# A change to a kernel

A Trainium2 kernel in raw Bass. Each change is traced through the code before it is run; then its result is given, and at the end why.

## The inputs

From the reference program:

~~~python
D_MODEL = 1024
BATCH = 1
SEQ = 512
DEPTH = 1
HEAD_DIM = 64
D_MIX = D_MODEL
N_FOX = (3 * D_MIX // 8) // HEAD_DIM
N_MOBA = (3 * D_MIX // 8) // HEAD_DIM
D_FOX = N_FOX * HEAD_DIM
D_MOBA = N_MOBA * HEAD_DIM
D_LRU = D_MIX - D_FOX - D_MOBA
LRU_GROUP = HEAD_DIM
N_LRU_GROUPS = D_LRU // LRU_GROUP
N_OUT_HEADS = D_MIX // HEAD_DIM
Q_BLOCK = 128
MOBA_BLOCK = 256
MOBA_TOPK = 3
MOBA_Q_CHUNK = 64
CONV_WIDTH = 4
LRU_C = 8.0
D_FF = -(-8 * D_MODEL // (3 * 256)) * 256
ALPHA = (2 * DEPTH) ** 0.25
BETA = (8 * DEPTH) ** -0.25
LN_EPS = 1e-5
RMS_EPS = 1e-6
NEG = -1e30
IN_SIZES = [D_FOX, D_FOX, D_FOX, N_FOX,
            D_MOBA, D_MOBA, D_MOBA,
            D_LRU, D_LRU]
N_IN = sum(IN_SIZES)
IN_SPLITS = [int(s) for s in np.cumsum(IN_SIZES)[:-1]]
kernel_name = "hymba_fox_moba_rglru_deepnorm"
~~~

The reference program's inputs, by name, type and shape:

~~~text
x: float32 [1, 512, 1024]
w_in: float32 [1, 1024, 2822]
b_fgate: float32 [1, 6]
conv_w: float32 [1, 4, 256]
conv_b: float32 [1, 256]
w_rgate: float32 [1, 4, 64, 64]
b_rgate: float32 [1, 256]
w_igate: float32 [1, 4, 64, 64]
b_igate: float32 [1, 256]
lru_lambda: float32 [1, 256]
out_norm_g: float32 [1, 1024]
w_out: float32 [1, 1024, 1024]
ln1_g: float32 [1, 1024]
ln1_b: float32 [1, 1024]
w_ffn_gate: float32 [1, 1024, 2816]
w_ffn_up: float32 [1, 1024, 2816]
w_ffn_down: float32 [1, 2816, 1024]
ln2_g: float32 [1, 1024]
ln2_b: float32 [1, 1024]
~~~

## The kernel

This version passes the check below. Parts that the changes do not touch are left out, as marked.

~~~python
import math
from contextlib import ExitStack
import concourse.bass as bass
from concourse import mybir
def hymba_layer(nc, x, w_in, b_fgate, conv_w, conv_b, w_rgate, b_rgate, w_igate, b_igate, lru_lambda,
                out_norm_g, w_out, ln1_g, ln1_b, w_ffn_gate, w_ffn_up, w_ffn_down, ln2_g, ln2_b, out):
    F32 = mybir.dt.float32
    F32R = mybir.dt.float32r
    ALU = mybir.AluOpType
    ACT = mybir.ActivationFunctionType
    P = 128
    _, S, D = x.shape
    DC = D // P
    ST = S // P
    NFOX = b_fgate.shape[1]
    DH = w_rgate.shape[2]
    DLRU = conv_b.shape[1]
    DFOX = NFOX * DH
    DMOBA = D - DLRU - DFOX
    F = w_ffn_gate.shape[2]
    FT = F // P
    CW = conv_w.shape[1]
    H2 = S
    PAIRS = (DFOX + DMOBA) // P
    FOXP = DFOX // P
    MOBAP = DMOBA // P
    LT = DLRU // P
    YT = D // P
    ALPHA = 2 ** 0.25
    SCALE = 1.0 / math.sqrt(DH)
    BIG = 1e30
    LRU_C = 8.0
    LN_EPS = 1e-5
    RMS_EPS = 1e-6
    BN = 512
    C_FQ, C_FK, C_FV, C_FF = 0, DFOX, 2 * DFOX, 3 * DFOX
    C_MQ = C_FF + NFOX
    C_MK = C_MQ + DMOBA
    C_MV = C_MK + DMOBA
    C_LX = C_MV + DMOBA
    C_LG = C_LX + DLRU
    U_FF = 2 * LT
    U_QKV = U_FF + 1
    U_OUT = U_QKV + 3 * PAIRS
    U_FFN = U_OUT + YT
    U_DOWN = U_FFN + 2 * FT
    SLOTS = 4
    proj_col = [C_LX + P * t for t in range(LT)] + [C_LG + P * t for t in range(LT)] + [C_FF]
    for p in range(MOBAP):
        proj_col += [C_MQ + P * p, C_MK + P * p, C_MV + P * p]
    for p in range(FOXP):
        proj_col += [C_FQ + P * p, C_FK + P * p, C_FV + P * p]
    y_tile = [FOXP + MOBAP + t for t in range(LT)]
    y_tile += [FOXP + p for p in range(MOBAP)] + [p for p in range(FOXP)]
    NORMS = YT
    out_tiles = list(y_tile)
# ... lines 57 to 59 left out
    def sb(stack, name, shape, dt=F32):
        return stack.enter_context(nc.sbuf_tensor(name, shape, dt))
    def sem(name):
        return ctx.enter_context(nc.semaphore(name))
    raw = sb(common, "raw", [P, SLOTS, D])
    w_hi = sb(common, "w_hi", [P, SLOTS, D], F32R)
    w_lo = sb(common, "w_lo", [P, SLOTS, D], F32R)
    a_hi = sb(common, "a_hi", [P, DC, S], F32R)
    a_lo = sb(common, "a_lo", [P, DC, S], F32R)
    x_nat = sb(common, "x_nat", [P, ST, D])
    gb = sb(common, "gb", [P, 2, D])
    ident = sb(common, "ident", [P, P])
    stats = sb(common, "stats", [P, 2, D // BN, 6])
    mv = sb(common, "mv", [P, 2, 2])
    eps = sb(common, "eps", [P, 2])
    rstd_ln = sb(common, "rstd_ln", [P, 2])
    root_t = sb(common, "root_t", [P, 2, 3])
    mix = ExitStack()
    q_hi = sb(mix, "q_hi", [P, 2, S], F32R)
    q_lo = sb(mix, "q_lo", [P, 2, S], F32R)
    k_hi = sb(mix, "k_hi", [P, 2, S], F32R)
    k_lo = sb(mix, "k_lo", [P, 2, S], F32R)
    vT = sb(mix, "vT", [P, S])
    vv = sb(mix, "vv", [P, ST, 2, 2 * DH], F32R)
    yraw = sb(mix, "yraw", [P, 2, S])
    otmp = sb(mix, "otmp", [DH, 2, S])
    sq = sb(mix, "sq", [P, S])
    log_ms = sb(mix, "log_ms", [P, ST * 2])
    rstd = sb(mix, "rstd", [P, ST * 2, DH])
    yn = sb(mix, "yn", [P, YT, S])
    mask = sb(mix, "mask", [P, S])
    headmean = sb(mix, "headmean", [P, 2])
    gate_w = sb(mix, "gate_w", [P, 2 * LT, P])
    par_rows = sb(mix, "par_rows", [P, P])
    par = sb(mix, "par", [P, 32])
    lam = sb(mix, "lam", [P, 8, LT])
    fox_q = sb(mix, "fox_q", [P, 2, S], F32R)
    fox_g = sb(mix, "fox_g", [P, S], F32R)
    fox_k = sb(mix, "fox_k", [P, S], F32R)
    onehot = sb(mix, "onehot", [P, NFOX])
    bf = sb(mix, "bf", [NFOX, 1])
    nmax = sb(mix, "nmax", [P, 2])
    rsum = sb(mix, "rsum", [P, 2])
    rinv = sb(mix, "rinv", [P, 2])
    lru = ExitStack()
    xb = sb(lru, "xb", [P, LT, CW - 1 + S])
    ri = sb(lru, "ri", [P, 2, LT, S])
    xc = sb(lru, "xc", [P, LT, S])
    a_t = sb(lru, "a_t", [P, LT, S])
    th = sb(lru, "th", [P, LT, S])
    lru.close()
    att = ExitStack()
    PT_STRIDE = S - P
    PT_COLS = (ST - 1) * PT_STRIDE + S
    pt_hi = sb(att, "pt_hi", [P, 2, PT_COLS], F32R)
    pt_lo = sb(att, "pt_lo", [P, 2, PT_COLS], F32R)
    smask = sb(att, "smask", [P, 2, S])
    prob = sb(att, "prob", [P, 2, 2, S])
    att.close()
    mix.close()
    ffn = ExitStack()
    hid = sb(ffn, "hid", [P, FT * S])
    h_hi = sb(ffn, "h_hi", [P, SLOTS, S], F32R)
    h_lo = sb(ffn, "h_lo", [P, SLOTS, S], F32R)
    silu = sb(ffn, "silu", [P, 2, S])
    z = sb(ffn, "z", [P, 2, D])
    ffn.close()
    lg = yn[:, YT - 2 - LT:YT - 2, :]
    def fg(k):
        return gb[0:NFOX, k // 2, k % 2 * S:(k % 2 + 1) * S] if k < 4 else yn[0:NFOX, YT + 3 - k, :]
    psum = ctx.enter_context(nc.psum_tensor("psum", [P, 8, H2], F32))
    B_SCORE, B_TRANS, B_OUT = 2, 4, 6
# ... lines 132 to 156 left out
    ff_read = sem("ff_read")
    forget_log = sem("forget_log")
    forget_sum = sem("forget_sum")
    fox_ready = sem("fox_ready")
    fox_q_done = sem("fox_q_done")
    lru_done = sem("lru_done")
    sq_done = sem("sq_done")
    ms_mm = sem("ms_mm")
    ms_read = sem("ms_read")
    rstd_spread = sem("rstd_spread")
    yn_done = sem("yn_done")
    q_hi_done = sem("q_hi_done")
    k_hi_done = sem("k_hi_done")
    q_lo_done = sem("q_lo_done")
    k_lo_done = sem("k_lo_done")
    vT_done = sem("vT_done")
    v_tr = sem("v_tr")
    v_hi_done = sem("v_hi_done")
    v_lo_done = sem("v_lo_done")
    scores = sem("scores")
    masked = sem("masked")
    exps = sem("exps")
    probs = sem("probs")
    p_tr = sem("p_tr")
    pt_hi_done = sem("pt_hi_done")
    pt_lo_done = sem("pt_lo_done")
    pv_done = sem("pv_done")
    o_copied = sem("o_copied")
    half_added = sem("half_added")
    y_hi_done = sem("y_hi_done")
    y_lo_done = sem("y_lo_done")
# ... lines 188 to 202 left out
    rstd_ln_done = sem("rstd_ln_done")
    root_refined = sem("root_refined")
    out_ready = sem("out_ready")
    out_stored = [sem("out_stored0"), sem("out_stored1")]
    rows_down = sem("rows_down")
    dve_step = sem("dve_step")
    w_in_v = w_in[0].rearrange("(c p) n -> p c n", p=P)
    gate_v = w_ffn_gate[0].rearrange("(c p) n -> p c n", p=P)
    up_v = w_ffn_up[0].rearrange("(c p) n -> p c n", p=P)
    x_v = x[0].rearrange("(t p) d -> p t d", p=P)
    out_v = out[0].rearrange("(t p) d -> p t d", p=P)
    def f32(ap):
        return ap.bitcast(F32)
    def unit(u):
        return u % SLOTS
    def score_no(p, i, h):
        return (p * ST + i) * 2 + h + 1
    def by_key(buf, h, i):
        row = buf[:, h, i * P:(i + 1) * P]
        return bass.AP(row.tensor, row.offset, [row.ap[0], [PT_STRIDE, i + 1], [1, P]])
    def blocks(bank, n):
        return psum[:, bank, 0:n * P].rearrange("p (j c) -> p j c", c=P)
    mean_squares = psum[:, B_OUT + 1, 0:2 * ST]
    def x1_blocks(s, b):
        return psum[:, 2 * s + b, :].rearrange("p (c n) -> p c n", n=P)
    def heads(part):
        return vv[:, :, :, part * DH:(part + 1) * DH]
    def v_blocks():
        return psum[:, B_TRANS, :].rearrange("p (t h c) -> p t h c", t=ST, h=2)
    def wait_y(eng, n):
        if n < LT:
            eng.wait_ge(lru_done, n + 1)
        else:
            eng.wait_ge(half_added, 2 * (n - LT) + 2)
    R_CONV, R_CONVB, R_BR = 0, CW * LT, (CW + 1) * LT
    R_BI, R_LAM, R_G = R_BR + LT, R_BR + 2 * LT, R_BR + 3 * LT
    NPAR = R_G + YT
    PAR_DMAS = 7
    DOWN_TURNS = (FT - 6) // 4
    ATANH = [1.0 / (2 * n + 1) for n in range(1, 9)]
    block = ctx.enter_context(nc.Block())
    @block.sync
    def _(sp):
        def load(u, dst, src):
            if u >= SLOTS:
                sp.wait_ge(w_lo_done, u - SLOTS + 1)
            sp.dma_start(dst, src).then_inc(raw_in[unit(u)], 16)
        def by_chunk(u):
            return raw[:, unit(u), :].rearrange("p (c n) -> p c n", c=DC)
        W = D // ST
        for g in range(ST):
# ... lines 254 to 274 left out
        for s in range(ST):
            for b in range(2 if s < ST - 1 else 1):
                cols = slice(b * BN, (b + 1) * BN)
                sp.wait_ge(out_ready, 2 * s + b + 1)
                sp.dma_start(out_v[:, s, cols], z[:, s % 2, cols]).then_inc(out_stored[s % 2], 16)
        for b in range(2):
            sp.wait_ge(out_stored[b], 32 * (ST // 2))
    @block.gpsimd
    def _(pool):
        steps = [0]
        def settle(ins):
            steps[0] += 1
            ins.then_inc(pool_step, 1)
            pool.wait_ge(pool_step, steps[0])
        settle(nc.gpsimd.memset(ident[:, :], 0.0))
        nc.gpsimd.affine_select(out=ident[:, :], in_=ident[:, :], compare_op=ALU.not_equal, fill=1.0, base=0,
                                pattern=[[-1, P]], channel_multiplier=1).then_inc(ident_made, 1)
        settle(nc.gpsimd.memset(gate_w[:, :, :], 0.0))
        for g, w in enumerate((w_rgate, w_igate)):
            for t in range(LT):
                for b in range(2):
                    pool.dma_start(gate_w[b * DH:(b + 1) * DH, g * LT + t, b * DH:(b + 1) * DH],
                                   w[0, 2 * t + b, :, :]).then_inc(gate_in, 16)
        nc.gpsimd.memset(xb[:, :, 0:CW - 1], 0.0).then_inc(pad_made, 1)
# ... lines 299 to 301 left out
        for b in range(2):
            settle(nc.gpsimd.memset(headmean[b * DH:(b + 1) * DH, b:b + 1], 1.0 / DH))
        settle(nc.gpsimd.memset(mask[:, :], 0.0))
        settle(nc.gpsimd.affine_select(out=mask[:, S - P:S], in_=mask[:, S - P:S], compare_op=ALU.is_ge, fill=BIG,
                                       base=0, pattern=[[-1, P]], channel_multiplier=1))
        settle(nc.gpsimd.memset(onehot[:, :], 0.0))
        for b in range(4):
            settle(nc.gpsimd.affine_select(out=onehot[:, :], in_=onehot[:, :], compare_op=ALU.not_equal, fill=1.0,
                                           base=-32 * b, pattern=[[-1, NFOX]], channel_multiplier=1))
        settle(nc.gpsimd.memset(f32(fox_g[:, :]), 0.0))
        settle(nc.gpsimd.memset(f32(fox_k[:, :]), 0.0))
        for b, (buf, v) in enumerate(((fox_g, 1.0), (fox_g, 1.0), (fox_k, -1.0), (fox_k, -1.0))):
            ins = nc.gpsimd.memset(f32(buf[32 * b:32 * b + NFOX, :]), v)
            if b < 3:
                settle(ins)
        ins.then_inc(consts_made, 1)
        def add_times(dst, a, c, b):
            settle(nc.gpsimd.tensor_scalar(fg(0), a, c, None, ALU.add))
            settle(nc.gpsimd.tensor_tensor(dst, fg(0), b, ALU.mult))
        pool.wait_ge(logexp_done, 4)
        pool.wait_ge(ff_read, 1)
        settle(nc.gpsimd.tensor_scalar(fg(3), fg(1), 8.0 / 49, -24.0 / 49, ALU.mult, ALU.add))
        for _ in range(3):
            add_times(fg(4), fg(1), 2.0, fg(3))
            add_times(fg(3), fg(4), 2.0, fg(3))
        settle(nc.gpsimd.tensor_tensor(fg(3), fg(1), fg(3), ALU.mult))
        settle(nc.gpsimd.tensor_tensor(fg(4), fg(3), fg(3), ALU.mult))
        settle(nc.gpsimd.tensor_scalar(fg(5), fg(4), ATANH[-1], None, ALU.mult))
        for c in reversed(ATANH[:-1]):
            add_times(fg(5), fg(5), c, fg(4))
        add_times(fg(5), fg(5), 1.0, fg(3))
        settle(nc.gpsimd.tensor_scalar(fg(5), fg(5), 2.0, None, ALU.mult))
        nc.gpsimd.tensor_tensor(fg(0), fg(5), fg(2), ALU.add).then_inc(forget_log, 1)
        pool.wait_ge(forget_sum, 1)
        f_hi = f32(fox_k[0:NFOX, :])
        nc.gpsimd.tensor_copy(fox_k[0:NFOX, :], fg(1)).then_inc(fox_ready, 1)
        nc.gpsimd.tensor_copy(fox_g[64:64 + NFOX, :], fg(1)).then_inc(fox_ready, 1)
        pool.wait_ge(fox_ready, 2)
        nc.gpsimd.tensor_tensor(fox_k[32:32 + NFOX, :], fg(1), f_hi, ALU.subtract).then_inc(fox_ready, 1)
        nc.gpsimd.tensor_tensor(fox_g[96:96 + NFOX, :], fg(1), f_hi, ALU.subtract).then_inc(fox_ready, 1)
        pool.wait_ge(fox_ready, 4)
        for p in range(MOBAP, PAIRS):
            pool.wait_ge(scores, score_no(p - 1, ST - 1, 1))
            for h in range(2):
                head = 2 * (p - MOBAP) + h
                nc.gpsimd.tensor_scalar(fox_q[:, h, :], f32(fox_g[:, :]), onehot[:, head:head + 1], None, ALU.mult)\
                  .then_inc(fox_q_done, 1)
        def refine_root(n, s):
            k = n * ST + s
            r, t = rstd_ln[:, s % 2:s % 2 + 1], root_t[:, s % 2, :]
            if k >= 2:
                pool.wait_ge(x1_done, min(2 * (k - 1), 2 * ST))
                if k - 2 >= ST:
                    pool.wait_ge(out_ready, 2 * (k - 1 - ST))
            pool.wait_ge(var_done, k + 1)
            settle(nc.gpsimd.tensor_scalar(t[:, 0:1], mv[:, s % 2, 1:2], LN_EPS, None, ALU.add))
            pool.wait_ge(rstd_ln_done, k + 1)
            settle(nc.gpsimd.tensor_tensor(t[:, 1:2], t[:, 0:1], r, ALU.mult))
            settle(nc.gpsimd.tensor_tensor(t[:, 1:2], t[:, 1:2], r, ALU.mult))
            settle(nc.gpsimd.tensor_scalar(t[:, 1:2], t[:, 1:2], -0.5, 1.5, ALU.mult, ALU.add))
            nc.gpsimd.tensor_tensor(t[:, 2:3], t[:, 1:2], r, ALU.mult).then_inc(root_refined, 1)
        for s in range(ST - 1):
            refine_root(0, s)
        for u in range(U_FFN, U_FFN + 2):
            pool.wait_ge(w_hi_done, u + 1)
            nc.gpsimd.tensor_tensor(w_lo[:, unit(u), :], raw[:, unit(u), :], f32(w_hi[:, unit(u), :]), ALU.subtract)\
              .then_inc(w_lo_done, 1)
        refine_root(0, ST - 1)
# ... lines 370 to 372 left out
    def _(act):
# ... lines 374 to 381 left out
        def split_w(u, turn=0):
            act.wait_ge(raw_in[unit(u)], turn * 16 + 16 * (u // SLOTS + 1))
            if u >= SLOTS:
                act.wait_ge(unit_used, turn * 4 + (u - SLOTS + 1))
            nc.scalar.activation(w_hi[:, unit(u), :], raw[:, unit(u), :], ACT.Copy).then_inc(w_hi_done, 1)
        for c in range(DC):
            if c == 2:
                split_w(0)
            act.wait_ge(x_tr, c + 1)
            nc.scalar.activation(a_hi[:, c, :], psum[:, 2 + c % 6, :], ACT.Copy).then_inc(x_hi_done, 1)
        split_w(1)
        for t in range(LT):
            split_w(t + 2)
            act.wait_ge(unit_used, t + 1)
            nc.scalar.activation(xb[:, t, CW - 1:], psum[:, t % 2, :], ACT.Copy).then_inc(xb_done, 1)
        for t in range(LT):
            split_w(LT + t + 2)
# ... lines 399 to 409 left out
        act.wait_ge(logexp_done, 1)
        nc.scalar.activation(lam[:, 1, :], lam[:, 0, :], ACT.Exp, scale=-1.0).then_inc(logexp_done, 1)
        act.wait_ge(unit_used, U_FF + 1)
        act.wait_ge(par_in, 16 * PAR_DMAS)
        nc.scalar.activation(fg(0), psum[0:NFOX, U_FF % 2, :], ACT.Abs, bias=bf[:, 0:1]).then_inc(logexp_done, 1)
        act.wait_ge(logexp_done, 3)
        nc.scalar.activation(fg(1), fg(0), ACT.Exp, scale=-1.0).then_inc(logexp_done, 1)
        split_w(U_QKV + 2)
        act.wait_ge(log_decay_done, 2)
        act.wait_ge(gates_done, LT)
        for t in range(LT):
            nc.scalar.activation(a_t[:, t, :], ri[:, 0, t, :], ACT.Exp, scale=lam[:, 6, t:t + 1]).then_inc(decay_done, 1)
            nc.scalar.activation(th[:, t, :], ri[:, 0, t, :], ACT.Tanh, scale=lam[:, 7, t:t + 1]).then_inc(decay_done, 1)
        def q_high(p, u):
            act.wait_ge(unit_used, u + 1)
            nc.scalar.activation(q_hi[:, p % 2, :], psum[:, u % 2, :], ACT.Copy, scale=-SCALE).then_inc(q_hi_done, 1)
        def k_high(p, u):
            act.wait_ge(unit_used, u + 1)
            nc.scalar.activation(k_hi[:, p % 2, :], psum[:, u % 2, :], ACT.Copy).then_inc(k_hi_done, 1)
        def v_copy(p, u):
            act.wait_ge(unit_used, u + 1)
            if p >= 1:
                act.wait_ge(v_tr, p)
            nc.scalar.activation(vT[:, :], psum[:, u % 2, :], ACT.Copy).then_inc(vT_done, 1)
        def square(n):
            wait_y(act, n)
            if n >= 1:
                act.wait_ge(ms_mm, n)
            nc.scalar.activation(sq[:, :], yraw[:, n % 2, :], ACT.Square).then_inc(sq_done, 1)
        def rms(n):
            act.wait_ge(ms_mm, n + 1)
            if n >= 1:
                act.wait_ge(rstd_spread, n)
            nc.scalar.activation(log_ms[:, :], mean_squares, ACT.Ln, bias=eps[:, 0:1]).then_inc(ms_read, 1)
            act.wait_ge(ms_read, n + 1)
            nc.scalar.activation(rstd[:, :, :], log_ms[:, :].unsqueeze(2).to_broadcast([P, ST * 2, DH]), ACT.Exp,
                                 scale=-0.5).then_inc(rstd_done, 1)
        def rstd_rows(n, s):
            k = n * ST + s
            act.wait_ge(var_done, k + 1)
            r = rstd_ln[:, s % 2:s % 2 + 1]
            nc.scalar.activation(r, mv[:, s % 2, 1:2], ACT.Ln, bias=eps[:, 1:2]).then_inc(var_log, 1)
            act.wait_ge(var_log, k + 1)
            nc.scalar.activation(r, r, ACT.Exp, scale=-0.5).then_inc(rstd_ln_done, 1)
        def y_high(n):
            act.wait_ge(yn_done, n + 1)
            act.wait_ge(unit_used, U_OUT)
            nc.scalar.activation(a_hi[:, n, :], yn[:, n, :], ACT.Copy).then_inc(y_hi_done, 1)
        def exponentials(p, i):
            for h in range(2):
                n = score_no(p, i, h)
                act.wait_ge(masked, n)
                if n > 4:
                    act.wait_ge(p_tr, n - 4)
                nc.scalar.activation(prob[:, i % 2, h, 0:(i + 1) * P], smask[:, h, 0:(i + 1) * P], ACT.Exp, scale=-1.0,
                                     bias=nmax[:, h:h + 1], accum_out=rsum[:, h:h + 1]).then_inc(exps, 1)
        def transposed_hi(p, i):
            for h in range(2):
                act.wait_ge(p_tr, score_no(p, i, h))
                if i == 0 and p >= 1:
                    act.wait_ge(pv_done, 2 * (p - 1) + h + 1)
                nc.scalar.activation(by_key(pt_hi, h, i), blocks(B_TRANS + h, i + 1), ACT.Copy).then_inc(pt_hi_done, 1)
        def attend(p, u):
            more = p + 1 < PAIRS
            if not more:
                y_high(0)
            act.wait_ge(v_tr, p + 1)
            if p >= 1:
                act.wait_ge(pv_done, 2 * p)
            nc.scalar.activation(heads(0), v_blocks(), ACT.Copy).then_inc(v_hi_done, 1)
            exponentials(p, 0)
            if more:
# ... lines 482 to 489 left out
            transposed_hi(p, 0)
            if not more:
                values_out(p - 1)
            if p == 0:
# ... lines 494 to 507 left out
            split_w(u + 3)
            if not more:
                square(p + 1)
            exponentials(p, 3)
# ... lines 512 to 520 left out
        def values_out(p):
            for h in range(2):
                act.wait_ge(pv_done, 2 * p + h + 1)
                if p >= 1:
                    act.wait_ge(half_added, 2 * p + h - 1)
                nc.scalar.activation(otmp[:, h, :], psum[DH:P, B_OUT + h, :], ACT.Copy).then_inc(o_copied, 1)
        q_high(0, U_QKV)
        act.wait_ge(root_arg, 1)
# ... lines 529 to 544 left out
        def x1_high(s):
            for b in range(2):
                act.wait_ge(x1_tr, 2 * s + b + 1)
                nc.scalar.activation(a_hi[:, 4 * b:4 * b + 4, s * P:(s + 1) * P], x1_blocks(s, b), ACT.Copy)\
                  .then_inc(x1_hi_done, 1)
        rstd_rows(0, 0)
# ... lines 551 to 558 left out
        def ffn_turn(it):
            for f in range(2):
                for k in range(2):
                    split_w(U_FFN + 2 + 2 * f + k, it)
                act.wait_ge(unit_used, it * 4 + (U_FFN + 2 * f + 1))
                if it is not first:
                    act.wait_ge(hid_done, it * 2 + (f - 1))
                nc.scalar.activation(silu[:, f, :], psum[:, 2 * f, :], ACT.Silu).then_inc(silu_done, 1)
# ... lines 567 to 570 left out
        def split_h(f, turn=0):
            if f >= SLOTS:
                act.wait_ge(unit_used, turn * 4 + (U_DOWN + f - SLOTS + 1))
            act.wait_ge(hid_done, turn * 4 + (f + 1))
            nc.scalar.activation(h_hi[:, f % SLOTS, :], hid[:, bass.ds(turn * (4 * S) + f * S, S)], ACT.Copy)\
              .then_inc(h_hi_done, 1)
        split_h(0)
# ... lines 578 to 595 left out
    def _(dve):
        steps = [0]
        def step(ins):
            steps[0] += 1
            ins.then_inc(dve_step, 1)
            return steps[0]
        def settled(n=None):
            dve.wait_ge(dve_step, n or steps[0])
        def split_w(u, turn=0):
            dve.wait_ge(w_hi_done, turn * 4 + (u + 1))
            nc.vector.tensor_tensor(w_lo[:, unit(u), :], raw[:, unit(u), :], f32(w_hi[:, unit(u), :]), ALU.subtract)\
              .then_inc(w_lo_done, 1)
        def log_sigmoid(t):
# ... lines 609 to 611 left out
            settled()
            step(nc.vector.tensor_tensor(t(3), t(1), t(4), ALU.mult))
            settled()
            step(nc.vector.tensor_tensor(t(4), t(3), t(3), ALU.mult))
            settled()
            step(nc.vector.tensor_scalar(t(5), t(4), ATANH[-1], None, ALU.mult))
            for c in reversed(ATANH[:-1]):
                settled()
                step(nc.vector.scalar_tensor_tensor(t(5), t(5), c, t(4), ALU.add, ALU.mult))
            settled()
            step(nc.vector.scalar_tensor_tensor(t(5), t(5), 1.0, t(3), ALU.add, ALU.mult))
            settled()
            step(nc.vector.scalar_tensor_tensor(t(0), t(5), -2.0, t(2), ALU.mult, ALU.add))
            settled()
        def q_low(p, u):
            dve.wait_ge(q_hi_done, p + 1)
            nc.vector.scalar_tensor_tensor(q_lo[:, p % 2, :], psum[:, u % 2, :], -SCALE, f32(q_hi[:, p % 2, :]),
                                           ALU.mult, ALU.subtract).then_inc(q_lo_done, 1)
        def k_low(p, u):
            dve.wait_ge(k_hi_done, p + 1)
            nc.vector.tensor_tensor(k_lo[:, p % 2, :], psum[:, u % 2, :], f32(k_hi[:, p % 2, :]), ALU.subtract)\
              .then_inc(k_lo_done, 1)
        for c in range(DC):
            if c == 2:
                split_w(0)
            dve.wait_ge(x_hi_done, c + 1)
            nc.vector.tensor_tensor(a_lo[:, c, :], psum[:, 2 + c % 6, :], f32(a_hi[:, c, :]), ALU.subtract)\
              .then_inc(x_lo_done, 1)
        split_w(1)
        dve.wait_ge(par_tr, 1)
        nc.vector.tensor_copy(par[:, 0:NPAR], psum[:, 7, 0:NPAR]).then_inc(par_done, 1)
        dve.wait_ge(par_done, 1)
        for t in range(LT):
            split_w(t + 2)
            dve.wait_ge(xb_done, t + 1)
            dve.wait_ge(pad_made, 1)
            def tap(j):
                n = R_CONV + j * LT + t
                return xb[:, t, j:j + S], par[:, n:n + 1]
            src, w = tap(CW - 1)
            step(nc.vector.tensor_scalar(xc[:, t, :], src, w, par[:, R_CONVB + t:R_CONVB + t + 1], ALU.mult, ALU.add))
# ... lines 653 to 693 left out
        def norm(n):
            dve.wait_ge(rstd_spread, n + 1)
            g = R_G + y_tile[n]
            nc.vector.scalar_tensor_tensor(yn[:, n, :], yraw[:, n % 2, :], par[:, g:g + 1],
                                           psum[:, B_OUT, :], ALU.mult, ALU.mult).then_inc(yn_done, 1)
        def y_low(n):
            dve.wait_ge(y_hi_done, n + 1)
            nc.vector.tensor_tensor(a_lo[:, n, :], yn[:, n, :], f32(a_hi[:, n, :]), ALU.subtract).then_inc(y_lo_done, 1)
        def mask_scores(p, i):
            w = (i + 1) * P
            for h in range(2):
                n = score_no(p, i, h)
                dve.wait_ge(scores, n)
                if n > 2:
                    dve.wait_ge(exps, n - 2)
                nc.vector.tensor_tensor_reduce(out=smask[:, h, 0:w], in0=psum[:, B_SCORE + h, 0:w], in1=mask[:, S - w:S],
                                               scale=1.0, scalar=BIG, op0=ALU.add, op1=ALU.min,
                                               accum_out=nmax[:, h:h + 1]).then_inc(masked, 1)
        def normalise(p, i):
            for h in range(2):
                dve.wait_ge(exps, score_no(p, i, h))
                step(nc.vector.reciprocal(rinv[:, h:h + 1], rsum[:, h:h + 1]))
            for h in range(2):
                settled()
                row = prob[:, i % 2, h, 0:(i + 1) * P]
                nc.vector.tensor_scalar(row, row, rinv[:, h:h + 1], None, ALU.mult).then_inc(probs, 1)
        def transposed_lo(p, i):
            for h in range(2):
                dve.wait_ge(pt_hi_done, score_no(p, i, h))
                nc.vector.tensor_tensor(by_key(pt_lo, h, i), blocks(B_TRANS + h, i + 1), f32(by_key(pt_hi, h, i)),
                                        ALU.subtract).then_inc(pt_lo_done, 1)
        def attend(p, u):
            more = p + 1 < PAIRS
# ... lines 727 to 729 left out
            dve.wait_ge(v_hi_done, p + 1)
            nc.vector.tensor_tensor(heads(1), v_blocks(), f32(heads(0)), ALU.subtract).then_inc(v_lo_done, 1)
            normalise(p, 0)
            if not more:
# ... lines 734 to 767 left out
        def values_sum(p):
            for h in range(2):
                dve.wait_ge(o_copied, 2 * p + h + 1)
                nc.vector.tensor_tensor(yraw[h * DH:(h + 1) * DH, (p + LT) % 2, :], psum[0:DH, B_OUT + h, :],
                                        otmp[:, h, :], ALU.add).then_inc(half_added, 1)
# ... lines 773 to 781 left out
        for n in range(SLOTS, YT):
            split_w(U_OUT + n)
        def layer_norm(n, s, dst, summed, done, between=None):
            k = n * ST + s
            m = mv[:, s % 2, :]
            root = root_t[:, s % 2, 2:3]
            half = [slice(b * BN, (b + 1) * BN) for b in range(2)]
            zs = [z[:, s % 2, half[b]] for b in range(2)]
            added = []
# ... lines 791 to 800 left out
            scaled = [step(nc.vector.scalar_tensor_tensor(zs[b], zs[b], m[:, 0:1], gb[:, 0, half[b]],
                                                          ALU.subtract, ALU.mult)) for b in range(2)]
            if between and s == ST - 1:
                between()
            dve.wait_ge(root_refined, k + 1)
            for b in range(2):
                settled(scaled[b])
                nc.vector.scalar_tensor_tensor(dst[:, half[b]], zs[b], root, gb[:, 1, half[b]],
                                               ALU.mult, ALU.add).then_inc(done, 1)
            if between and s < ST - 1:
                between()
        def x1_low(s):
            for b in range(2):
                dve.wait_ge(x1_hi_done, 2 * s + b + 1)
                cols = slice(s * P, (s + 1) * P)
                nc.vector.tensor_tensor(a_lo[:, 4 * b:4 * b + 4, cols], x1_blocks(s, b),
                                        f32(a_hi[:, 4 * b:4 * b + 4, cols]), ALU.subtract).then_inc(x1_lo_done, 1)
        dve.wait_ge(gb_in, 32)
        for s in range(ST):
# ... lines 820 to 822 left out
        def ffn_turn(it):
            for f in range(2):
                for k in range(2):
                    split_w(U_FFN + 2 + 2 * f + k, it)
                dve.wait_ge(silu_done, it * 2 + (f + 1))
                dve.wait_ge(unit_used, it * 4 + (U_FFN + 2 * f + 2))
                nc.vector.tensor_tensor(hid[:, bass.ds(it * (2 * S) + f * S, S)], psum[:, 2 * f + 1, :], silu[:, f, :],
                                        ALU.mult).then_inc(hid_done, 1)
# ... lines 831 to 833 left out
        def split_h(f, turn=0):
            dve.wait_ge(h_hi_done, turn * 4 + (f + 1))
            nc.vector.tensor_tensor(h_lo[:, f % SLOTS, :], hid[:, bass.ds(turn * (4 * S) + f * S, S)],
                                    f32(h_hi[:, f % SLOTS, :]), ALU.subtract).then_inc(h_lo_done, 1)
        split_h(0)
        split_h(1)
# ... lines 840 to 851 left out
        for s in range(ST):
            if s >= 2:
                dve.wait_ge(out_stored[s % 2], 32 * (s // 2))
            layer_norm(1, s, z[:, s % 2, :], rows_down, out_ready)
    @block.tensor
    def _(pe):
        def three(dst, s_hi, s_lo, m_hi, m_lo, start, stop):
            nc.tensor.matmul(dst, s_hi, m_hi, start=start, stop=False)
            nc.tensor.matmul(dst, s_hi, m_lo, start=False, stop=False)
            return nc.tensor.matmul(dst, s_lo, m_hi, start=False, stop=stop)
        def unit_ready(u, turn=0):
            pe.wait_ge(w_lo_done, turn * 4 + (u + 1))
        def chunk(dst, u, c, rows=slice(0, S)):
            cols = slice(c * P, (c + 1) * P)
            return three(dst, w_hi[:, unit(u), cols], w_lo[:, unit(u), cols], a_hi[:, c, rows], a_lo[:, c, rows],
                         c == 0, c == DC - 1)
        def bank_free(u):
            v = u - 2
            if 0 <= v < LT:
                pe.wait_ge(xb_done, v + 1)
            elif LT <= v < 2 * LT:
                pe.wait_ge(gelu_done, v - LT + 1)
            elif v == U_FF:
                pe.wait_ge(ff_read, 1)
            elif v > U_FF:
                p, k = divmod(v - U_QKV, 3)
                pe.wait_ge((q_lo_done, k_lo_done, vT_done)[k], p + 1)
        def project(u, quarter):
            if quarter == 0:
                unit_ready(u)
                bank_free(u)
            for c in range(2 * quarter, 2 * quarter + 2):
                if u == 0:
                    pe.wait_ge(x_lo_done, c + 1)
                last = chunk(psum[:, u % 2, :], u, c)
            if quarter == 3:
                last.then_inc(unit_used, 1)
        def gates():
            pe.wait_ge(conv_done, LT)
            pe.wait_ge(gate_in, 16 * 4 * LT)
            for g in range(2):
                for t in range(LT):
                    last = nc.tensor.matmul(psum[:, 2 + g * LT + t, :], gate_w[:, g * LT + t, :], xc[:, t, :],
                                            start=True, stop=True)
            last.then_inc(gates_mm, 1)
        def mean_square(n):
            pe.wait_ge(sq_done, n + 1)
            if n >= 1:
                pe.wait_ge(ms_read, n)
            for t in range(ST):
                last = nc.tensor.matmul(mean_squares[:, 2 * t:2 * t + 2], sq[:, t * P:(t + 1) * P], headmean[:, :],
                                        start=True, stop=True)
            last.then_inc(ms_mm, 1)
        def spread_rstd(n):
            pe.wait_ge(rstd_done, n + 1)
            if n >= 1:
                pe.wait_ge(yn_done, n)
            for t in range(ST):
                last = nc.tensor.transpose(psum[:, B_OUT, t * P:(t + 1) * P], rstd[:, 2 * t:2 * t + 2, :]
                                           .rearrange("p h c -> p (h c)"), ident[:, :])
            last.then_inc(rstd_spread, 1)
        def transpose_v(p):
            pe.wait_ge(vT_done, p + 1)
            if p >= 1:
                pe.wait_ge(pt_lo_done, score_no(p - 1, ST - 1, 0))
            for t in range(ST):
                last = nc.tensor.transpose(psum[:, B_TRANS, t * P:(t + 1) * P], vT[:, t * P:(t + 1) * P], ident[:, :])
            last.then_inc(v_tr, 1)
        def score(p, i):
            w = (i + 1) * P
            if i == 0:
                pe.wait_ge(q_lo_done, p + 1)
                pe.wait_ge(k_lo_done, p + 1)
            for h in range(2):
                n = score_no(p, i, h)
                if n > 2:
                    pe.wait_ge(masked, n - 2)
                dst = psum[:, B_SCORE + h, 0:w]
                rows = slice(h * DH, (h + 1) * DH)
                cols = slice(i * P, (i + 1) * P)
                fox = p >= MOBAP
                if fox:
                    pe.wait_ge(fox_q_done, 2 * (p - MOBAP) + h + 1)
                    nc.tensor.matmul(dst, fox_q[:, h, cols], fox_k[:, 0:w], start=True, stop=False)
                b = p % 2
                three(dst, q_hi[rows, b, cols], q_lo[rows, b, cols], k_hi[rows, b, 0:w], k_lo[rows, b, 0:w],
                      not fox, True).then_inc(scores, 1)
        def transpose_p(p, i):
            for h in range(2):
                n = score_no(p, i, h)
                pe.wait_ge(probs, n)
                if n > 2:
                    pe.wait_ge(pt_lo_done, n - 2)
                if i == 0 and h == 0:
                    pe.wait_ge(v_lo_done, p + 1)
                for j in range(i + 1):
                    last = nc.tensor.transpose(psum[:, B_TRANS + h, j * P:(j + 1) * P],
                                               prob[:, i % 2, h, j * P:(j + 1) * P], ident[:, :])
                last.then_inc(p_tr, 1)
        def values(p, h):
            pe.wait_ge(pt_lo_done, score_no(p, ST - 1, h))
            pe.wait_ge(yn_done, p + 2)
            if p >= 1:
                pe.wait_ge(half_added, 2 * (p - 1) + h + 1)
            for j in range(ST):
                cols = slice(j * PT_STRIDE + j * P, j * PT_STRIDE + S)
                for buf in (pt_hi, pt_lo):
                    last = nc.tensor.matmul(psum[:, B_OUT + h, j * P:S], vv[:, j, h, :], buf[:, h, cols],
                                            start=(j == 0 and buf is pt_hi), stop=(j == ST - 1 and buf is pt_lo))
            last.then_inc(pv_done, 1)
        def rows_times(s, a_parts, w_slot, first, last_one, only=None):
            hi, lo = (a[:, s * P:(s + 1) * P] for a in a_parts)
            steps = [(hi, w_hi, 0), (hi, w_hi, 1), (hi, w_lo, 0), (hi, w_lo, 1), (lo, w_hi, 0), (lo, w_hi, 1)]
            for k in (only if only is not None else range(6)):
                a, w, half = steps[k]
                last = nc.tensor.matmul(psum[:, 2 * s + half, :], a, w[:, w_slot, half * S:(half + 1) * S],
                                        start=first and k < 2, stop=last_one and k >= 4)
            return last
        HALF = [(0, 2, 4), (1, 3, 5)]
        def mix_rows(s, n, only=None):
            if s == 0 or n >= SLOTS:
                unit_ready(U_OUT + n)
                pe.wait_ge(y_lo_done, n + 1)
            return rows_times(s, (a_hi[:, n, :], a_lo[:, n, :]), unit(U_OUT + n), n == 0, n == YT - 1, only)
        def attend(p, beside):
            take = iter(beside)
            def piece(n=1):
                for _ in range(n):
                    next(take)()
            if p + 1 == PAIRS:
# ... lines 982 to 1001 left out
                values(p, 1)
                return
            piece()
            transpose_v(p)
# ... lines 1006 to 1039 left out
        for u in range(U_FF):
            for quarter in range(4):
                project(u, quarter)
            if u == 0:
                pe.wait_ge(par_in, 16 * PAR_DMAS)
                pe.wait_ge(x_lo_done, DC)
                nc.tensor.transpose(psum[:, 7, 0:NPAR], par_rows[0:NPAR, :], ident[0:NPAR, 0:NPAR]).then_inc(par_tr, 1)
            if u == U_FF - 2:
                gates()
# ... lines 1049 to 1052 left out
        for p in range(PAIRS):
# ... lines 1054 to 1058 left out
            attend(p, beside)
        pe.wait_ge(masked, score_no(PAIRS - 1, ST - 1, 1))
        for n in range(SLOTS):
            mix_rows(1, n)
        mean_square(NORMS - 1)
        pe.wait_ge(pt_lo_done, score_no(PAIRS - 1, ST - 1, 1))
        for n in range(SLOTS):
            mix_rows(2, n)
# ... lines 1067 to 1071 left out
        def transpose_x1(s):
            for c in range(DC):
                if c % 4 == 0:
                    pe.wait_ge(x1_done, 2 * s + c // 4 + 1)
                last = nc.tensor.transpose(psum[:, 2 * s + c // 4, (c % 4) * P:(c % 4 + 1) * P],
                                           x_nat[:, s, c * P:(c + 1) * P], ident[:, :])
                if c % 4 == 3:
                    last.then_inc(x1_tr, 1)
                elif c == 0 and s == ST - 2:
                    last.then_inc(unit_used, 1)
# ... lines 1082 to 1094 left out
        for rows in range(2):
            for k in range(2):
                pe.wait_ge(x1_lo_done, 4 * (rows + 1))
                unit_ready(U_FFN + k)
                for c in range(DC):
# ... lines 1100 to 1105 left out
        def ffn_turn(it, units=range(4)):
            for k in units:
                unit_ready(U_FFN + k, it)
                if it is not first:
                    pe.wait_ge((silu_done, hid_done)[k % 2], it * 2 + (k // 2 - 1))
                for c in range(DC):
                    last = chunk(psum[:, k, :], U_FFN + k, c)
                last.then_inc(unit_used, 1)
# ... lines 1114 to 1117 left out
        def down(f, s, only=None):
            return rows_times(s, (h_hi[:, f % SLOTS, :], h_lo[:, f % SLOTS, :]), unit(U_DOWN + f),
                              f == 0, f == FT - 1, only)
        def down_ready(f, turn=0):
            unit_ready(U_DOWN + f, turn)
            pe.wait_ge(h_lo_done, turn * 4 + (f + 1))
# ... lines 1124 to 1150 left out
_INS = ['x', 'w_in', 'b_fgate', 'conv_w', 'conv_b', 'w_rgate', 'b_rgate', 'w_igate', 'b_igate', 'lru_lambda',
        'out_norm_g', 'w_out', 'ln1_g', 'ln1_b', 'w_ffn_gate', 'w_ffn_up', 'w_ffn_down', 'ln2_g', 'ln2_b']
def kernel(**inputs):
# ... lines 1154 to 1158 left out
    for name in _INS:
        a = np.ascontiguousarray(inputs[name])
        arrays[f"in_{name}_dram"] = a
        args.append(nc.dram_tensor(f"in_{name}_dram", a.shape, mybir.dt.from_np(a.dtype), kind="ExternalInput").ap())
    shape = np.shape(inputs['x'])
    args.append(nc.dram_tensor("out_0_dram", shape, mybir.dt.float32, kind="ExternalOutput").ap())
# ... lines 1165 to 1168 left out
~~~

## The check

Each version is built for the chip and then run in the instruction-level simulator with its race detector on. The run must end, and the outputs must be finite and agree with the reference within bounds. A version can fail by a data race, a semaphore race, a deadlock, NaN or inf, wrong values, a read of memory that it has not written, or a refusal by the build. The simulator fills memory that was never written with NaN and refuses most reads of bytes that still belong to an earlier tile.

## Change 1, to the kernel above

~~~diff
--- before.py
+++ after.py
@@ -75,9 +75,8 @@
     rstd_ln = sb(common, "rstd_ln", [P, 2])
     root_t = sb(common, "root_t", [P, 2, 3])
     mix = ExitStack()
-    q_hi = sb(mix, "q_hi", [P, 2, S], F32R)
-    q_lo = sb(mix, "q_lo", [P, 2, S], F32R)
-    k_hi = sb(mix, "k_hi", [P, 2, S], F32R)
+    qq = sb(mix, "qq", [P, 2, 2, S], F32R)
+    kk = sb(mix, "kk", [P, 2, 2, S], F32R)
     k_lo = sb(mix, "k_lo", [P, 2, S], F32R)
     vT = sb(mix, "vT", [P, S])
     vv = sb(mix, "vv", [P, ST, 2, 2 * DH], F32R)
@@ -89,7 +88,6 @@
     yn = sb(mix, "yn", [P, YT, S])
     mask = sb(mix, "mask", [P, S])
     headmean = sb(mix, "headmean", [P, 2])
-    gate_w = sb(mix, "gate_w", [P, 2 * LT, P])
     par_rows = sb(mix, "par_rows", [P, P])
     par = sb(mix, "par", [P, 32])
     lam = sb(mix, "lam", [P, 8, LT])
@@ -107,6 +105,7 @@
     xc = sb(lru, "xc", [P, LT, S])
     a_t = sb(lru, "a_t", [P, LT, S])
     th = sb(lru, "th", [P, LT, S])
+    gate_w = sb(lru, "gate_w", [P, 2 * LT, P])
     lru.close()
     att = ExitStack()
     PT_STRIDE = S - P
@@ -169,6 +168,7 @@
     k_hi_done = sem("k_hi_done")
     q_lo_done = sem("q_lo_done")
     k_lo_done = sem("k_lo_done")
+    k_copied = sem("k_copied")
     vT_done = sem("vT_done")
     v_tr = sem("v_tr")
     v_hi_done = sem("v_hi_done")
@@ -215,6 +215,10 @@
         return ap.bitcast(F32)
     def unit(u):
         return u % SLOTS
+    def own(h):
+        return slice(h * DH, (h + 1) * DH)
+    def other(h):
+        return own(1 - h)
     def score_no(p, i, h):
         return (p * ST + i) * 2 + h + 1
     def by_key(buf, h, i):
@@ -315,23 +319,34 @@
             if b < 3:
                 settle(ins)
         ins.then_inc(consts_made, 1)
+        def copy_keys(p):
+            for h in range(2):
+                pool.wait_ge(k_hi_done, 2 * p + h + 1)
+                if p >= 2:
+                    pool.wait_ge(scores, score_no(p - 2, ST - 1, 1))
+                nc.gpsimd.tensor_copy(kk[other(h), p % 2, h, :], f32(kk[own(h), p % 2, h, :])).then_inc(k_copied, 1)
         def add_times(dst, a, c, b):
             settle(nc.gpsimd.tensor_scalar(fg(0), a, c, None, ALU.add))
             settle(nc.gpsimd.tensor_tensor(dst, fg(0), b, ALU.mult))
         pool.wait_ge(logexp_done, 4)
         pool.wait_ge(ff_read, 1)
         settle(nc.gpsimd.tensor_scalar(fg(3), fg(1), 8.0 / 49, -24.0 / 49, ALU.mult, ALU.add))
-        for _ in range(3):
+        for k in range(3):
             add_times(fg(4), fg(1), 2.0, fg(3))
             add_times(fg(3), fg(4), 2.0, fg(3))
+            if k == 0:
+                copy_keys(0)
         settle(nc.gpsimd.tensor_tensor(fg(3), fg(1), fg(3), ALU.mult))
         settle(nc.gpsimd.tensor_tensor(fg(4), fg(3), fg(3), ALU.mult))
         settle(nc.gpsimd.tensor_scalar(fg(5), fg(4), ATANH[-1], None, ALU.mult))
         for c in reversed(ATANH[:-1]):
             add_times(fg(5), fg(5), c, fg(4))
+            if c == ATANH[3]:
+                copy_keys(1)
         add_times(fg(5), fg(5), 1.0, fg(3))
         settle(nc.gpsimd.tensor_scalar(fg(5), fg(5), 2.0, None, ALU.mult))
         nc.gpsimd.tensor_tensor(fg(0), fg(5), fg(2), ALU.add).then_inc(forget_log, 1)
+        copy_keys(2)
         pool.wait_ge(forget_sum, 1)
         f_hi = f32(fox_k[0:NFOX, :])
         nc.gpsimd.tensor_copy(fox_k[0:NFOX, :], fg(1)).then_inc(fox_ready, 1)
@@ -346,6 +361,8 @@
                 head = 2 * (p - MOBAP) + h
                 nc.gpsimd.tensor_scalar(fox_q[:, h, :], f32(fox_g[:, :]), onehot[:, head:head + 1], None, ALU.mult)\
                   .then_inc(fox_q_done, 1)
+            if p >= MOBAP:
+                copy_keys(p)
         def refine_root(n, s):
             k = n * ST + s
             r, t = rstd_ln[:, s % 2:s % 2 + 1], root_t[:, s % 2, :]
@@ -422,10 +439,13 @@
             nc.scalar.activation(th[:, t, :], ri[:, 0, t, :], ACT.Tanh, scale=lam[:, 7, t:t + 1]).then_inc(decay_done, 1)
         def q_high(p, u):
             act.wait_ge(unit_used, u + 1)
-            nc.scalar.activation(q_hi[:, p % 2, :], psum[:, u % 2, :], ACT.Copy, scale=-SCALE).then_inc(q_hi_done, 1)
+            for h in range(2):
+                nc.scalar.activation(qq[own(h), p % 2, h, :], psum[own(h), u % 2, :], ACT.Copy, scale=-SCALE)\
+                  .then_inc(q_hi_done, 1)
         def k_high(p, u):
             act.wait_ge(unit_used, u + 1)
-            nc.scalar.activation(k_hi[:, p % 2, :], psum[:, u % 2, :], ACT.Copy).then_inc(k_hi_done, 1)
+            for h in range(2):
+                nc.scalar.activation(kk[own(h), p % 2, h, :], psum[own(h), u % 2, :], ACT.Copy).then_inc(k_hi_done, 1)
         def v_copy(p, u):
             act.wait_ge(unit_used, u + 1)
             if p >= 1:
@@ -624,13 +644,16 @@
             step(nc.vector.scalar_tensor_tensor(t(0), t(5), -2.0, t(2), ALU.mult, ALU.add))
             settled()
         def q_low(p, u):
-            dve.wait_ge(q_hi_done, p + 1)
-            nc.vector.scalar_tensor_tensor(q_lo[:, p % 2, :], psum[:, u % 2, :], -SCALE, f32(q_hi[:, p % 2, :]),
-                                           ALU.mult, ALU.subtract).then_inc(q_lo_done, 1)
+            dve.wait_ge(q_hi_done, 2 * p + 2)
+            for h in range(2):
+                nc.vector.scalar_tensor_tensor(qq[other(h), p % 2, h, :], psum[own(h), u % 2, :], -SCALE,
+                                               f32(qq[own(h), p % 2, h, :]), ALU.mult, ALU.subtract)\
+                  .then_inc(q_lo_done, 1)
         def k_low(p, u):
-            dve.wait_ge(k_hi_done, p + 1)
-            nc.vector.tensor_tensor(k_lo[:, p % 2, :], psum[:, u % 2, :], f32(k_hi[:, p % 2, :]), ALU.subtract)\
-              .then_inc(k_lo_done, 1)
+            dve.wait_ge(k_hi_done, 2 * p + 2)
+            for h in range(2):
+                nc.vector.tensor_tensor(k_lo[own(h), p % 2, :], psum[own(h), u % 2, :], f32(kk[own(h), p % 2, h, :]),
+                                        ALU.subtract).then_inc(k_lo_done, 1)
         for c in range(DC):
             if c == 2:
                 split_w(0)
@@ -875,7 +898,7 @@
                 pe.wait_ge(ff_read, 1)
             elif v > U_FF:
                 p, k = divmod(v - U_QKV, 3)
-                pe.wait_ge((q_lo_done, k_lo_done, vT_done)[k], p + 1)
+                pe.wait_ge((q_lo_done, k_lo_done, vT_done)[k], (2 * p + 2, 2 * p + 2, p + 1)[k])
         def project(u, quarter):
             if quarter == 0:
                 unit_ready(u)
@@ -920,22 +943,23 @@
         def score(p, i):
             w = (i + 1) * P
             if i == 0:
-                pe.wait_ge(q_lo_done, p + 1)
-                pe.wait_ge(k_lo_done, p + 1)
+                pe.wait_ge(q_lo_done, 2 * p + 2)
+                pe.wait_ge(k_lo_done, 2 * p + 2)
+                pe.wait_ge(k_copied, 2 * p + 2)
             for h in range(2):
                 n = score_no(p, i, h)
                 if n > 2:
                     pe.wait_ge(masked, n - 2)
                 dst = psum[:, B_SCORE + h, 0:w]
-                rows = slice(h * DH, (h + 1) * DH)
                 cols = slice(i * P, (i + 1) * P)
                 fox = p >= MOBAP
                 if fox:
                     pe.wait_ge(fox_q_done, 2 * (p - MOBAP) + h + 1)
                     nc.tensor.matmul(dst, fox_q[:, h, cols], fox_k[:, 0:w], start=True, stop=False)
                 b = p % 2
-                three(dst, q_hi[rows, b, cols], q_lo[rows, b, cols], k_hi[rows, b, 0:w], k_lo[rows, b, 0:w],
-                      not fox, True).then_inc(scores, 1)
+                nc.tensor.matmul(dst, qq[:, b, h, cols], kk[:, b, h, 0:w], start=not fox, stop=False)
+                nc.tensor.matmul(dst, qq[own(h), b, h, cols], k_lo[own(h), b, 0:w], start=False, stop=True)\
+                  .then_inc(scores, 1)
         def transpose_p(p, i):
             for h in range(2):
                 n = score_no(p, i, h)
~~~

### Trace

1. The diff, hunk by hunk.
- SBUF: `q_hi`, `q_lo`, `k_hi` become `qq`, `kk` of shape [P,2,2,S]; `gate_w` moves from `mix` to `lru`.
- New semaphore `k_copied`; helpers `own(h)`, `other(h)`.
- Pool: new `copy_keys(p)` copies `kk[own]` to `kk[other]`. It is called for 0 and 1 inside the forget-log chain, for 2 after the `forget_log` increment, and for p = 3..5 in the `fox_q` loop.
- ACT: `q_high`, `k_high` are split per head, two increments each.
- DVE: `q_low` writes `qq[other(h)]`; `k_low` is split; waits become `2 * p + 2`.
- PE: the `q_lo_done` and `k_lo_done` counts in `bank_free` are doubled; `score` waits on `k_copied` and uses two matmuls instead of three.

2. Constants. S=512, ST=4, DH=64, NFOX=6, PAIRS=6, MOBAP=3, LT=2, U_FF=4, U_QKV=5. `score_no(p,i,h) = 8p+2i+h+1`, so `score_no(p,3,1) = 8p+8`.

3. Space. The three old buffers took 3×4096 = 12288 B per partition. `qq` plus `kk` take 16384 B, which adds 4096. `gate_w` (2048 B) leaves `mix`. `lru` was 4120+8192+3×4096 = 24600 B and becomes 26648. `att` has PT_COLS = 3×384+512 = 1664, so 13312×2+4096+8192 = 38912 B, and `att` still sets the peak of the overlay. Net growth is 2048 B.

4. Does `gate_w` now collide with `att`, which reuses the `lru` bytes? It sits at about offsets 24600–26650 of the overlay: the tail of `pt_lo` (13312–26624) and the first few bytes of `smask`. Its last reader is the PE `gates()`, issued at `u == U_FF - 2`. `smask` is written after `dve.wait_ge(scores, n)`, and `pt_lo` after `pt_hi_done`, which follows `p_tr`. The Trainium skill, PSUM — Partial Sum Buffer, states that MATMULs start and complete in program order, so those later increments cover the gate matmuls. The gate DMAs are covered by `pe.wait_ge(gate_in, 16 * 4 * LT)`. No collision.

5. Arithmetic. For head h, `qq[own]` holds q_hi, `qq[other]` holds q_lo, and both halves of `kk[:, b, h]` hold k_hi. The K=128 matmul gives q_hi·k_hi + q_lo·k_hi; the second adds q_hi·k_lo. These are the three terms of `three`. `start=not fox` stays on the first matmul of the group.

6. Counts. `q_hi_done`, `k_hi_done`, `q_lo_done`, `k_lo_done` each reach 2p+2 after pair p, matching the new waits in `q_low`, `k_low`, `bank_free`, `score`. `k_copied` reaches 2p+2 after `copy_keys(p)`; the copies come in order 0, 1, 2, 3, 4, 5, since `c == ATANH[3]` matches exactly one element of `ATANH[:-1]`. In `q_low` the SBUF input and PSUM input both start at `own(h)`; only the output moves, to partition 64 or 0.

7. Slot reuse of `kk`. `copy_keys(p)` writes slot p%2 after `scores >= 8(p-2)+8`, the last read of that slot by pair p−2. Its read of `kk[own]` follows `k_hi_done >= 2p+h+1`. Both accesses are fenced by those two lines.

8. Can `copy_keys(0)` and `copy_keys(1)` block Pool in a cycle? `copy_keys(0)` needs `k_high(0)`, unit 6; `q_high(0, U_QKV)` is printed before the attention, and nothing printed puts a Pool result from behind `copy_keys(0)` ahead of it. `copy_keys(1)` needs `k_high(1)`, unit 9, issued within the pair-0 phase. Pool then holds `forget_log` until pair 0 is under way, and until `copy_keys(1)` passes. The DVE wait on `forget_log` and the increment of `forget_sum` lie in left-out lines (653–693 or 734–767), so whether DVE blocks there before pair 0's work cannot be read. `copy_keys(2)` comes after the `forget_log` increment but before `pool.wait_ge(forget_sum, 1)`; `fox_ready` is needed only from pair 3.

9. The `fox_q` loop, by hand.
- p=3: `pool.wait_ge(scores, score_no(2, 3, 1))` = 24; two `fox_q` writes; then `copy_keys(3)`: `k_hi_done >= 7, 8`, `scores >= 16`. PE `score(3,0)` waits `k_copied >= 8`.
- p=4: `scores >= 32`; `fox_q`; `copy_keys(4)`.
- p=5: `scores >= 40`; `fox_q`; `copy_keys(5)`, `k_copied` = 12.
So the copy for pair p ≥ 3 appears only after all scores of pair p−1 finish. `score(p,0)` already needed `fox_q_done >= 2(p-3)+h+1`, which has the same precondition `scores >= 8p`. The added precondition is `k_hi_done >= 2p+2`, which `score(p,0)` already implied through `k_lo_done`. No new cycle arises here.

10. `copy_keys(2)` waits `k_hi_done >= 5, 6` and `scores >= 8`. `k_high(2)` needs `unit_used >= 13` (unit 12), projected beside pair 1. PE `score(2,0)` waits for it, after those projections in PE order, because it already waited on `k_lo_done` of pair 2. If DVE reaches its `forget_log` wait early, the chain is DVE → Pool (`copy_keys(1)`) → ACT `k_high(1)` → PE unit 9. Unit 9 needs `w_lo_done >= 10` and `bank_free(9)`: v=7, `vT_done >= 1`; unit 8 needs v=6, `k_lo_done >= 2` from DVE. A DVE wait on `forget_log` placed before `split_w(9)` or the pair-0 masking would close a cycle. The placement is in the part of `attend` that is left out, and the printed lines show no such wait.

11. Legality of the Pool copy. `tensor_copy(kk[other(h)...], f32(kk[own(h)...]))` is SBUF to SBUF over 64 partitions, from start 0 to start 64 and the reverse, fp32 into float32r. The Trainium skill, GPSIMD Engine Reference, says each core serves its own 16 partitions for ordinary compute. The kernel's own line `tensor_copy(fox_g[64:64 + NFOX, :], fg(1))` moves partitions 0–5 to 64–69 with the same types, so a shift by 64 is an expressible form. For a 64-partition span the Trainium skill does not say; this stays a small build risk.

12. Neighbours on one engine. On Pool the two copies touch different `h` planes, and the settled `fg` chain lives in `gb` and `yn`. On ACT the two halves write disjoint partitions. On DVE `q_low` h=0 reads `qq[0:64,b,0]` and writes `qq[64:128,b,0]`; h=1 reads `qq[64:128,b,1]` and writes `qq[0:64,b,1]`: disjoint.

13. PSUM banks. DVE reads bank u%2 only after both ACT reads (`2 * p + 2`); PE rewrites it after both DVE reads. In `score` the K=128 matmul is followed by a K=64 matmul into the same bank. For h=1 the latter is a row tile at partition 64, but the full-array matmul occupies those same rows, so they are not two disjoint row tiles running side by side. The passing FOX path has the same 128-row then 64-row sequence in one bank.

14. Write-after-read on `qq`, `kk[own]`, `k_lo`. `q_high(p)` and `k_high(p)` wait `unit_used` for a unit projected beside pair p−1, after pair p−2's scores in PE order. Pool's read of `kk[own]` for pair p−2 precedes `k_copied`, which `score(p-2,0)` awaited, so that overwrite is ordered as well. Every byte read by `qq[:, b, h]` and `kk[:, b, h]` is written first.

15. Weighing. No printed line yields a race, a wrong count or a wrong sum. The riskiest new access is Pool's cross-half write to `kk[other(h)]`, closed by `pool.wait_ge(scores, score_no(p - 2, ST - 1, 1))` before it and `pe.wait_ge(k_copied, 2 * p + 2)` after it. The remaining danger is a deadlock through the delayed `forget_log` (steps 8, 10), which the printed lines do not establish. The forecast is a pass.

Verdict before the run: it passes the check (chance of passing: 66 in 100).

### Result

The version failed with a data race.

~~~text
RaceCondition: Serialization hazard (Pool instruction with Q7 core 4 writing SBUF partitions 64-79 then Pool instruction with Q7 core 0 writing SBUF partitions 64-79): the earlier instruction is Pool instruction #81 and engine Pool is only synchronized with Pool instructions through #79 when the current instruction issues; two Q7 cores both reading, or both writing, the same 16 SBUF partitions at the same time can corrupt data and hang the Pool engine (seen on trn2 hardware). Make the Pool engine wait for the earlier instruction's completion before it issues the current one.
Earlier instruction:
I-369 :  PL TensorScalarPtr out=[dt.float32r@fox_q_set+512:[[1024, 128], [1, 512]]] in=[dt.float32@fox_g_set:[[512, 128], [1, 512]], dt.float32@onehot_set+1:[[6, 128], [1, 1]]] op0=AluOpType.mult reverse0=False op1=AluOpType.bypass reverse1=False apply_transpose=False is_tensor_scalar_addr=False is_scalar_tensor_tensor=False is_tensor_tensor_scan=False negate_second_output=False  update:S[fox_q_done]++1
Current instruction:
I-372 :  PL TensorCopy wait:S[scores]>=16 out=[dt.float32r@kk_set+132096:[[2048, 64], [1, 512]]] in=[dt.float32@kk_set+1024:[[2048, 64], [1, 512]]]  update:S[k_copied]++1
~~~

## Trying a fix

The current instruction is `copy_keys(3)`, h=0: `scores>=16` is `score_no(1, 3, 1)`. Its output offset 132096 is 64·2048 + 1024, so partition 64, slot 1, plane 0. The earlier one, #81, writes `fox_q[:, 1, :]` over 128 partitions. Q7 cores count from the operand's start partition, so partitions 64-79 belong to core 4 in #81 but core 0 in the copy. The added `copy_keys(p)` follows #81 directly; its waits on `k_hi_done` and `scores` cover no `fox_q` write. p=4 and p=5 repeat the slip. The repair must supply #81's completion before the copy. A wait on `fox_q_done` in the loop does so; inside `copy_keys` it would also hit calls 0 to 2, which precede every `fox_q` write, and hang them.

~~~diff
--- before.py
+++ after.py
@@ -362,6 +362,6 @@
                 nc.gpsimd.tensor_scalar(fox_q[:, h, :], f32(fox_g[:, :]), onehot[:, head:head + 1], None, ALU.mult)\
                   .then_inc(fox_q_done, 1)
-            if p >= MOBAP:
-                copy_keys(p)
+            pool.wait_ge(fox_q_done, 2 * (p - MOBAP) + 2)
+            copy_keys(p)
         def refine_root(n, s):
             k = n * ST + s
~~~

The counts 2, 4 and 6 are exactly the `fox_q` writes issued so far, so each wait ends on Pool's own earlier work and closes no cycle. In the other direction, `fox_q` at p=4 waits for `scores >= 32`, which PE reaches only after `k_copied >= 8`. Within one `copy_keys` call, each core keeps matching partitions. No space changes. The residual risk is a later fault in pairs 3 to 5 that the stop concealed. Chance of passing: 88 in 100.

The patched version passed the check.

The run bears out the cause, and the wait cures the fault; the patched version was not run on a chip. It gives up the overlap of each `copy_keys(p)` from p = 3 with the `fox_q` writes before it. "and hang them" is false: with the patch's formula, calls 0 to 2 would have the values -4, -2 and 0, none of which needs a `fox_q` write. Under `if p >= MOBAP:` the wait could also stand inside `copy_keys`.

## Why change 1 failed

The deciding rule comes from the message: two Q7 cores must not both write, or both read, the same 16 partitions unsynchronized, even in different tensors. The Trainium skill, GPSIMD Engine Reference, warns that consecutive Pool instructions are no barrier between cores.

In the original kernel, no printed partition-shifting Pool instruction followed `fox_q`, and `fox_ready` fenced the earlier shifted writes. The message reports corruption and hangs on trn2; no chip run is shown.

The trace in hindsight. Step 12 went wrong: "On Pool the two copies touch different `h` planes, and the settled `fg` chain lives in `gb` and `yn`." It assumed that disjoint bytes make Pool neighbours safe, and it skipped the `fox_q` writes that precede `copy_keys(p)` for p = 3 to 5. Step 9 listed "two `fox_q` writes; then `copy_keys(3)`" but tested only for cycles. Step 11 cited the GPSIMD page and saw the shift by 64, yet treated it as a build question and passed over that page's warning about consecutive instructions. Its reading that each core keeps to its own fixed 16 partitions is false for a shifted operand.

The printed code showed no Pool wait on `fox_q_done` before the shifted copy, whereas `pool.wait_ge(fox_ready, 4)` separates the earlier shifted writes from `fox_q`.

Step 15's "No printed line yields a race" is false. It also called the write to `kk[other(h)]` closed by the `scores` wait before it and the `k_copied` wait after it. The first does not cover the `fox_q` writes just before the copy, and the second is a wait of PE, so neither orders those Pool neighbours. The counts in steps 2, 3, 6 and 8 to 10 recount correctly. The feared `forget_log` deadlock did not occur in the patched version, which keeps `copy_keys(0)` to `copy_keys(2)` in place.

To carry over. When a Pool instruction is added with an operand that starts on a different partition than its neighbours' operands, list the Pool instructions before and after it. Check for a completion wait wherever different cores both write, or both read, the same 16-partition group, even in different tensors.
